# A change to a kernel

A Trainium2 kernel in raw Bass. Each change is traced through the code before it is run; then its result is given, and at the end why.

## The inputs

From the reference program:

~~~python
D_MODEL = 2048
BATCH = 1
SEQ = 256
DEPTH = 2
N_HEADS = 16
HEAD_DIM = D_MODEL // N_HEADS
BRANCH = N_HEADS * HEAD_DIM
PLE_DIM = 256
ROPE_THETA = 10000.0
SB_Q_BLOCK = 128
MOBA_BLOCK = 256
MOBA_TOPK = 3
MOBA_Q_CHUNK = 64
N_A = DEPTH // 2
N_B = DEPTH - N_A
DEEPNORM_ALPHA = (2.0 * DEPTH) ** 0.25
DEEPNORM_BETA = (8.0 * DEPTH) ** -0.25
LN_EPS = 1e-5
NEG_BIG = -1e30
kernel_name = 'yoco_stickbreak_moba_hybrid'
_drawn_inputs = setup_inputs
def setup_inputs(seed: int = 0) -> dict:
    key = jax.random.key(seed)
    ks = jax.random.split(key, 13)
    f32 = jnp.float32
    def nrm(k, shape, scale):
        return jax.random.normal(k, shape, f32) * scale
    return {
        'x': nrm(ks[0], (BATCH, SEQ, D_MODEL), 1.0),
        'p': nrm(ks[1], (DEPTH, BATCH, SEQ, PLE_DIM), 1.0),
        'w_in_a': nrm(ks[2], (N_A, D_MODEL, 4 * BRANCH), D_MODEL ** -0.5),
        'w_out_a': nrm(ks[3], (N_A, BRANCH, D_MODEL), BRANCH ** -0.5 * DEEPNORM_BETA),
        'w_kv': nrm(ks[4], (D_MODEL, 2 * BRANCH), D_MODEL ** -0.5),
        'ln_kv_g': 1.0 + nrm(ks[5], (D_MODEL,), 0.02),
        'ln_kv_b': nrm(ks[6], (D_MODEL,), 0.02),
        'w_in_b': nrm(ks[7], (N_B, D_MODEL, 2 * BRANCH), D_MODEL ** -0.5),
        'w_out_b': nrm(ks[8], (N_B, BRANCH, D_MODEL), BRANCH ** -0.5 * DEEPNORM_BETA),
        'ln_g': 1.0 + nrm(ks[9], (DEPTH, D_MODEL), 0.02),
        'ln_b': nrm(ks[10], (DEPTH, D_MODEL), 0.02),
        'w_ple': nrm(ks[11], (DEPTH, PLE_DIM, D_MODEL), PLE_DIM ** -0.5),
        'w_ple_gate': nrm(ks[12], (DEPTH, D_MODEL, D_MODEL), D_MODEL ** -0.5),
    }
def setup_inputs(seed=0):
    import zlib
    import numpy as np
    out = dict(_drawn_inputs(seed))
    spreads = {}
    factors = {'ln_kv_g': 8.0, 'ln_kv_b': 8.0}
    for name, (base, spread) in spreads.items():
        noise = np.random.default_rng([zlib.crc32(name.encode()), seed]).standard_normal(out[name].shape)
        drawn = base * np.exp(spread * noise) if base else spread * noise
        out[name] = jnp.asarray(drawn.astype(out[name].dtype))
    for name, factor in factors.items():
        out[name] = (out[name] * factor).astype(out[name].dtype)
    return out
~~~

## The kernel

This version passes the check below. Parts that the changes do not touch are left out, as marked.

~~~python
import math
from contextlib import ExitStack
import concourse.bass as bass
import numpy as np
from concourse import mybir
F32 = mybir.dt.float32
F32R = mybir.dt.float32r
BF16 = mybir.dt.bfloat16
ALU = mybir.AluOpType
ACT = mybir.ActivationFunctionType
AX = mybir.AxisListType
P = 128
NEG = -1e30
LN_EPS = 1e-5
COLS = 512
PIECE_K = 2
# ... lines 17 to 19 left out
def build(nc, xt, x, pt, w_in_a, w_out_a, w_kv, w_in_b, w_out_b, w_ple, w_ple_gate,
          ln_rows, ln_cols, rope, out):
    D, T = xt.shape
    TT = T // P
# ... lines 24 to 26 left out
    G = D // COLS
    PC = KT // PIECE_K
# ... lines 29 to 32 left out
    SC = 3 * P
# ... lines 34 to 54 left out
    S_OUT = [PC, PC + 4 * G]
    S_GATE = [PC + G, PC + 5 * G]
    S_X2 = PC + 2 * G
    S_KV = PC + 3 * G
    FIRST_ROWS = PC - PIECE_K
    OUT_ORDER = ([(c, j) for c in (0, 1) for j in range(FIRST_ROWS)]
                 + [(c, j) for c in (0, 1) for j in range(FIRST_ROWS, PC)]
                 + [(c, j) for c in range(2, G) for j in range(PC)])
    with ExitStack() as ctx:
        def sb(name, shape, dt=F32):
            return ctx.enter_context(nc.sbuf_tensor(name, [P, *shape], dt))
        def sem(name):
            return ctx.enter_context(nc.semaphore(name))
        raw = sb("raw", [RAWS, PIECE_K, COLS])
        w_hi = sb("w_hi", [SPLITS, PIECE_K, COLS], F32R)
        w_lo = sb("w_lo", [SPLITS, PIECE_K, COLS], F32R)
# ... lines 71 to 83 stand in the diff
        future = sb("future", [P], BF16)
        cos_sin = sb("cos_sin", [2, TT, HALF])
        ln_col = sb("ln_col", [3, 2, KT])
        stats = sb("stats", [TT, G, 6])
        moments = sb("moments", [TT, 2])
        var_eps = sb("var_eps", [TT])
        minus_half = sb("minus_half", [TT])
        rstd = sb("rstd", [TT])
        shift = sb("shift", [TT])
        neg_max = sb("neg_max", [2, 2 * TT])
        row_sum = sb("row_sum", [2, 2 * TT])
        acc = ctx.enter_context(nc.psum_tensor("acc", [P, 4 * COLS], F32))
        aux = ctx.enter_context(nc.psum_tensor("aux", [P, 4 * COLS], F32))
        x2_spill = nc.dram_tensor("x2_spill", [T, D], F32).ap()
        tokens = "p (t n) -> p t n"
        qn, kn, vn_a, zn_a = (big0[:, i * TT * COLS:(i + 1) * TT * COLS].rearrange(tokens, t=TT)
                              for i in range(4))
        q_all = big0[:, :].rearrange("p (h t) -> p h t", t=T)
        sz_all = big1[:, :].rearrange("p (h t) -> p h t", t=T)
        x_raw = big1[:, :].rearrange("p (k t) -> p k t", t=T)
        res = [big1[:, :].rearrange(tokens, t=TT), big0[:, :].rearrange(tokens, t=TT)]
        ple = [big0[:, :].rearrange(tokens, t=TT), big1[:, :].rearrange(tokens, t=TT)]
        HT = HG * T
        kT = heads[:, 0:HT].rearrange("p (h t) -> p h t", t=T)
        qT = heads[:, HT:2 * HT].rearrange("p (h t) -> p h t", t=T)
        prob = heads[:, 2 * HT:2 * HT + 4 * SC].rearrange("p (b h c) -> p b h c", b=2, c=SC)
        gt = heads[:, 2 * HT + 4 * SC:].rearrange("p (h t) -> p h t", t=T)
        gain = heads[:, 0:D]
        offset = heads[:, D:2 * D]
        rope_tmp = heads[:, 0:HT].rearrange("p (t h d) -> p t h d", t=TT, d=DH)
        roped_out = heads[:, 2 * HT:3 * HT].rearrange("p (t h d) -> p t h d", t=TT, d=DH)
        roped_rows = heads[:, 2 * HT:3 * HT].rearrange(tokens, t=TT)
        stage_kt = stage[:, :].rearrange("p (k t) -> p k t", t=T)
        stage_tn = stage[:, :].rearrange(tokens, t=TT)
        p_raw = stage[:, 0:PIECE_K * T].rearrange("p (k t) -> p k t", t=T)
        p_act = act0[:, :, KT - PIECE_K:KT, :]
        aux_b = aux[:, :].rearrange("p (b n) -> p b n", n=COLS)
        aux_kt = [aux[:, 0:HT].rearrange("p (k t) -> p k t", t=T),
                  aux[:, HT:2 * HT].rearrange("p (k t) -> p k t", t=T)]
        def acc_of(parity):
            if isinstance(parity, int):
                return acc[:, parity * 2 * COLS:(parity + 1) * 2 * COLS].rearrange(tokens, t=TT)
            return acc[:, bass.ts(parity, 2 * COLS)].rearrange(tokens, t=TT)
        def quarter(ap, c):
            return ap[:, HG * c:HG * c + HG] if isinstance(c, int) else ap[:, bass.ds(c * HG, HG)]
        def columns(ap, c):
            return ap[:, :, COLS * c:COLS * c + COLS] if isinstance(c, int) else ap[:, :, bass.ts(c, COLS)]
        def scores_of(b):
            return aux_b[:, 2 * b:2 * b + 2, 0:SC]
        w_landed = [sem(f"dma_w_landed{i}") for i in range(RAWS)]
        x_landed = [sem(f"dma_x_landed{i}") for i in range(PC)]
        tables_landed = sem("dma_tables_landed")
        res_landed = [sem(f"dma_res_landed{i}") for i in range(G)]
        p_landed = sem("dma_p_landed")
        ln_rows_landed = sem("dma_ln_rows_landed")
        x2_spilled = sem("dma_x2_spilled")
        out_stored = sem("dma_out_stored")
        consts_done = sem("pool_consts_done")
        rstd_done = sem("pool_rstd_done")
        gained = sem("pool_gained")
        x1_ready = sem("pool_x1_ready")
        q_group_ready = sem("pool_q_group_ready")
        hi_ready = sem("act_hi_ready")
        act_hi = sem("act_operand_hi")
        p_hi = sem("act_p_hi")
        qT_ready = sem("act_qT_ready")
        kT_ready = sem("act_kT_ready")
        abs_done = sem("act_abs_done")
        exp_done = sem("act_exp_done")
# ... lines 153 to 158 stand in the diff
        normed_1 = sem("act_normed_1")
        lo_ready = sem("dve_lo_ready")
        act_ready = sem("dve_operand_ready")
        p_ready = sem("dve_p_ready")
        chunk_evac = sem("dve_chunk_evac")
# ... lines 164 to 169 stand in the diff
        neg_max_ready = sem("dve_neg_max_ready")
        inv_ready = sem("dve_inv_ready")
        probs_ready = sem("dve_probs_ready")
        stats_done = sem("dve_stats_done")
        moments_done = sem("dve_moments_done")
        var_done = sem("dve_var_done")
        shift_done = sem("dve_shift_done")
        normed_0 = sem("dve_normed_0")
        full_ready = sem("dve_full_ready")
        x2_sum = sem("dve_x2_sum")
        x2_ready = sem("dve_x2_ready")
        piece_used = sem("pe_piece_used")
        tile_0_done = sem("pe_tile_0_done")
        qT_psum = sem("pe_qT_psum")
        kT_psum = sem("pe_kT_psum")
        scores_ready = sem("pe_scores_ready")
        cum_ready = sem("pe_cum_ready")
# ... lines 187 to 193 left out
        def _(sp):
            def load(n, r, matrix, j, c):
                rows = matrix[j * PIECE_K * P:(j + 1) * PIECE_K * P, :]
                cols = rows[:, c * COLS:(c + 1) * COLS] if isinstance(c, int) else rows[:, bass.ts(c, COLS)]
                if not isinstance(n, int) or n >= RAWS:
                    sp.wait_ge(lo_ready, n - RAWS + 1)
                sp.dma_start(raw[:, r % RAWS], cols.rearrange("(k p) n -> p k n", p=P)) \
                    .then_inc(w_landed[r % RAWS], 16)
            def load_chunk(n, base, matrix, c):
                for j in range(PC):
                    load(n + j, (base + j) % SPLITS, matrix, j, c)
            wa = w_in_a[0]
            for j in range(PC):
                sp.dma_start(x_raw[:, PIECE_K * j:PIECE_K * (j + 1), :],
# ... lines 208 to 211 left out
            with sp.Fori(0, G - 1) as g:
# ... lines 213 to 219 left out
            def load_out_ple_gate(layer, w_out):
# ... lines 221 to 225 left out
                with sp.Fori(0, G) as c:
                    load_chunk(c * PC + N_GATE[layer], N_GATE[layer], w_ple_gate[layer], c)
            load_out_ple_gate(0, w_out_a[0])
            with sp.Fori(0, 2 * G) as c:
                load_chunk(c * PC + N_Q, N_Q, w_in_b[0], c)
            with sp.Fori(0, G) as g:
                n = g * (2 * PC) + N_KV
                load_chunk(n, N_KV, w_kv, g)
                load_chunk(n + PC, N_KV, w_kv, g + G)
            load_out_ple_gate(1, w_out_b[0])
            with sp.Fori(0, G - 1) as c:
                sp.wait_ge(x2_ready, c + (G + 1))
                sp.dma_start(out[:, bass.ts(c, COLS)].rearrange("(t p) n -> p t n", p=P),
                             columns(res[1], c)).then_inc(out_stored, 16)
            for t in range(TT):
                sp.wait_ge(x2_ready, 2 * G + t)
                sp.dma_start(out[t * P:(t + 1) * P, (G - 1) * COLS:], columns(res[1], G - 1)[:, t]) \
                    .then_inc(out_stored, 16)
            sp.wait_ge(out_stored, 16 * (G - 1 + TT))
        @block.gpsimd
        def _(pool):
            for ap, value in ((ident, 0.0), (neg_upper, -1.0), (neg_ones, -1.0), (past, 1.0),
                              (not_past, 0.0), (future, 0.0), (minus_half, -0.5)):
                nc.gpsimd.memset(ap[:, :], value).then_inc(consts_done, 1)
            pool.wait_ge(consts_done, 7)
            for ap, op, fill, step, mult in ((ident, ALU.not_equal, 1.0, -1, 1),
                                             (neg_upper, ALU.is_ge, 0.0, -1, 1),
                                             (past, ALU.is_gt, 0.0, 1, -1),
                                             (not_past, ALU.is_gt, NEG, 1, -1),
                                             (future, ALU.is_ge, NEG, -1, 1)):
                nc.gpsimd.affine_select(out=ap[:, :], in_=ap[:, :], compare_op=op, fill=fill, base=0,
                                        pattern=[[step, P]], channel_multiplier=mult) \
                    .then_inc(consts_done, 1)
            pool.wait_ge(consts_done, 8)
            nc.gpsimd.tensor_copy(ident16[:, :], ident[:, :]).then_inc(consts_done, 1)
            def load_res(layer, src):
                for c in range(G):
                    pool.dma_start(columns(res[layer], c),
                                   src[:, c * COLS:(c + 1) * COLS].rearrange("(t p) n -> p t n", p=P)) \
                        .then_inc(res_landed[c], 16)
            def load_p(layer):
                pool.dma_start(p_raw, pt[layer].rearrange("(k p) t -> p k t", p=P)).then_inc(p_landed, 16)
            def load_ln_rows(layer):
                for i, row in enumerate((gain, offset)):
                    pool.dma_start(row, ln_rows[layer, i:i + 1, :].broadcast_to((P, D))) \
                        .then_inc(ln_rows_landed, 16)
            def inverse_std(k):
                pool.wait_ge(var_done, k + 1)
                nc.gpsimd.tensor_tensor(rstd[:, :], var_eps[:, :], minus_half[:, :], ALU.pow) \
                    .then_inc(rstd_done, 1)
            def gain_and_offset(layer):
                pool.wait_ge(ln_rows_landed, 32 * (layer + 1))
                for c in range(G):
                    x1 = columns(res[layer], c)
                    row = lambda r: r[:, c * COLS:(c + 1) * COLS].unsqueeze(1).broadcast_to((P, TT, COLS))
                    pool.wait_ge(lnT_psum, (2 * G if layer else 0) + c + 1)
                    nc.gpsimd.tensor_tensor(x1, x1, row(gain), ALU.mult).then_inc(gained, 1)
                    pool.wait_ge(gained, layer * G + c + 1)
                    nc.gpsimd.tensor_tensor(x1, x1, row(offset), ALU.add).then_inc(x1_ready, 1)
            pool.wait_ge(act_ready, PC)
# ... lines 286 to 292 stand in the diff
            inverse_std(0)
            gain_and_offset(0)
            with pool.Fori(0, G) as c:
                pool.wait_ge(x2_ready, c + 1)
                pool.dma_start(x2_spill[:, bass.ts(c, COLS)].rearrange("(t p) n -> p t n", p=P),
                               columns(res[0], c)).then_inc(x2_spilled, 16)
            inverse_std(1)
            with pool.Fori(0, G) as g:
                pool.wait_ge(qT_ready, g + (G + 1))
                pool.wait_ge(scores_ready, g * 2 + 2 * G)
                nc.gpsimd.tensor_copy(qT[:, :, :], quarter(q_all, g)).then_inc(q_group_ready, 1)
            pool.wait_ge(q_group_ready, G)
            pool.wait_ge(x2_spilled, 16 * G)
            load_res(1, x2_spill)
            pool.wait_ge(act_ready, S_KV + G)
            load_p(1)
            pool.wait_ge(act_ready, S_OUT[1] + G)
# ... lines 310 to 313 left out
        def _(act):
            def split(n, r):
                act.wait_ge(w_landed[r % RAWS], n * 4 + (16 - 4 * (r % RAWS)))
                if not isinstance(n, int) or n >= SPLITS:
                    act.wait_ge(piece_used, n - SPLITS + 1)
                nc.scalar.activation(w_hi[:, r], raw[:, r % RAWS], ACT.Copy).then_inc(hi_ready, 1)
            def pieces(n, base, after=None, count=PC, before=None):
                for j in range(count):
                    for step in (before or {}).get(j, ()):
                        step()
                    if not isinstance(n, int) or n + j + SPLITS < PIECES:
                        split(n + (j + SPLITS), (base + j) % SPLITS)
                    for step in (after or {}).get(j, ()):
                        step()
            def operand_hi(dst, src, c):
                nc.scalar.activation(quarter(dst[:, 0], c), src, ACT.Copy).then_inc(act_hi, 1)
            def copy_qT(k, dst):
                act.wait_ge(qT_psum, k + 1)
                nc.scalar.activation(dst, aux_kt[0], ACT.Copy, scale=SCALE).then_inc(qT_ready, 1)
            def copy_kT(k):
                act.wait_ge(kT_psum, k + 1)
                nc.scalar.activation(kT, aux_kt[1], ACT.Copy).then_inc(kT_ready, 1)
            def exp_abs(k, b):
                act.wait_ge(scores_ready, k * 2 + (b + 1))
                nc.scalar.activation(prob[:, b], scores_of(b), ACT.Abs).then_inc(abs_done, 1)
                act.wait_ge(abs_done, k * 2 + (b + 1))
                nc.scalar.activation(prob[:, b], prob[:, b], ACT.Exp, scale=-1.0).then_inc(exp_done, 1)
            def log_1p(k):
# ... lines 342 to 347 stand in the diff
            def silu_z(k, dst, src):
                act.wait_ge(zT_psum, k + 1)
                nc.scalar.activation(dst, src, ACT.Silu).then_inc(sz_ready, 1)
            def gated_hi(k, c):
                act.wait_ge(gated, k + 1)
                operand_hi(act1, gt, c)
            def silu_z_group(k):
                act.wait_ge(act_ready, k + S_OUT[0])
                silu_z(k, gt, aux[:, :].rearrange("p (b s n) -> p b s n", b=2, s=2)[:, :, 1])
            def softmax_exp(k, b):
                act.wait_ge(neg_max_ready, (k - G) * 2 + (b + 1))
                for t in range(TT):
                    for h in range(2):
                        lo, hi = (0, P) if t == 0 else (P, SC)
                        i = 2 * t + h
                        last = nc.scalar.activation(prob[:, b, h, lo:hi], aux_b[:, 2 * b + h, lo:hi], ACT.Exp,
                                                    bias=neg_max[:, b, i:i + 1],
                                                    accum_out=row_sum[:, b, i:i + 1])
                last.then_inc(probs_raw, 1)
            def copy_probsT(k, b):
                act.wait_ge(probsT_psum, (k - G) * 2 + (b + 1))
                nc.scalar.activation(prob[:, b], scores_of(b), ACT.Copy).then_inc(w_ready, 1)
            for j in range(PC):
                act.wait_ge(x_landed[j], 16)
                part = slice(PIECE_K * j, PIECE_K * (j + 1))
                nc.scalar.activation(act0[:, 0, part], x_raw[:, part], ACT.Copy).then_inc(act_hi, 1)
                split(j, j)
            def after_k(k):
# ... lines 376 to 382 stand in the diff
                return {2: [lambda: silu_z_group(k)], 3: [lambda: gated_hi(k, k)]}
            pieces(0, 0)
            pieces(PC, 0, after_k(0))
            with act.Fori(0, G - 1) as g:
                n = g * (4 * PC) + 2 * PC
                pieces(n, 0, after_v(g))
                pieces(n + PC, 0, after_z(g))
                pieces(n + 2 * PC, 0, gate_group(g))
                pieces(n + 3 * PC, 0, after_k(g + 1))
            pieces(N_OUT[0] - 2 * PC, 0, after_v(G - 1))
            pieces(N_OUT[0] - PC, 0, after_z(G - 1))
            def split_p(layer):
                act.wait_ge(p_landed, 16 * (layer + 1))
                act.wait_ge(piece_used, N_OUT[layer])
                nc.scalar.activation(p_act[:, 0], p_raw, ACT.Copy).then_inc(p_hi, 1)
            def ple_out(layer, c):
                act.wait_ge(piece_used, N_PLE[layer] + c + 1)
                src = (aux if c < 2 else acc)[:, (c % 2) * 2 * COLS:(c % 2 + 1) * 2 * COLS]
                nc.scalar.activation(columns(ple[layer], c), src.rearrange(tokens, t=TT), ACT.Copy) \
                    .then_inc(ple_evac, 1)
            def normalise(k, src, dst):
                act.wait_ge(shift_done, k + 1)
                nc.scalar.activation(dst[:, 1], src[:, 1], ACT.Identity, bias=shift[:, 1:2],
# ... lines 406 to 409 left out
            def sigmoid_gate(layer, c, parity):
                act.wait_ge(piece_used, c * PC + (N_GATE[layer] + PC))
# ... lines 412 to 419 left out
            def out_ple_gate(layer, after_out):
# ... lines 421 to 436 left out
                if layer:
                    for t in range(TT):
                        act.wait_ge(*((tile_0_done, LAYERS + 1) if t == 0 else (piece_used, PIECES)))
# ... lines 440 to 469 left out
        def _(dve):
            def split(n, r):
                dve.wait_ge(hi_ready, n + 1)
                nc.vector.tensor_tensor(w_lo[:, r], raw[:, r % RAWS], w_hi[:, r].bitcast(F32), ALU.subtract) \
                    .then_inc(lo_ready, 1)
            def pieces(n, base, after=None, count=PC, before=None):
                for j in range(count):
                    for step in (before or {}).get(j, ()):
                        step()
                    if not isinstance(n, int) or n + j + SPLITS < PIECES:
                        split(n + (j + SPLITS), (base + j) % SPLITS)
                    for step in (after or {}).get(j, ()):
                        step()
            def operand_lo(s, dst, src, c):
                dve.wait_ge(act_hi, s + 1)
                nc.vector.tensor_tensor(quarter(dst[:, 1], c), src, quarter(dst[:, 0], c).bitcast(F32),
                                        ALU.subtract).then_inc(act_ready, 1)
            def evacuate(n_end, parity, dst):
                dve.wait_ge(piece_used, n_end)
                nc.vector.tensor_scalar(dst, acc_of(parity), 1.0, None, ALU.mult).then_inc(chunk_evac, 1)
            def softplus(k, b):
                dve.wait_ge(ln_done, k * 2 + (b + 1))
                nc.vector.scalar_tensor_tensor(out=prob[:, b], in0=scores_of(b), scalar=0.0, in1=prob[:, b],
                                               op0=ALU.max, op1=ALU.add).then_inc(sp_raw, 1)
                dve.wait_ge(sp_raw, k * 2 + (b + 1))
                for h in range(2):
                    diagonal = prob[:, b, h].rearrange("p (s c) -> p s c", c=P)[:, 0:3:2]
# ... lines 497 to 502 stand in the diff
                o = aux[:, :].rearrange("p (b s n) -> p b s n", b=2, s=2)[:, :, 0]
                nc.vector.tensor_tensor(gt.rearrange("p (b h) t -> p b (h t)", b=2), o,
                                        sz.rearrange("p (b h) t -> p b (h t)", b=2), ALU.mult).then_inc(gated, 1)
            def gated_lo(k, c, s):
                operand_lo(s, act1, gt, c)
            for j in range(PC):
                dve.wait_ge(act_hi, j + 1)
                part = slice(PIECE_K * j, PIECE_K * (j + 1))
                nc.vector.tensor_tensor(act0[:, 1, part], x_raw[:, part], act0[:, 0, part].bitcast(F32),
                                        ALU.subtract).then_inc(act_ready, 1)
# ... lines 513 to 520 stand in the diff
            pieces(0, 0, chunk_end(0, 0, qn))
# ... lines 522 to 534 stand in the diff
                r = columns(res[layer], c)
                nc.vector.scalar_tensor_tensor(out=r, in0=r, scalar=ALPHA, in1=acc_of(c % 2),
                                               op0=ALU.mult, op1=ALU.add).then_inc(chunk_evac, 1)
                dve.wait_ge(chunk_evac, C_OUT[layer] + c + 1)
                statistics(r, c)
            def add_last_residual(layer):
                c = G - 1
                dve.wait_ge(res_landed[c], 16 * (layer + 1))
                r = columns(res[layer], c)
                for t, (done, count, added) in enumerate((
                        (tile_0_done, layer + 1, tile_0_added),
                        (piece_used, N_PLE[layer], chunk_evac))):
                    dve.wait_ge(done, count)
                    nc.vector.scalar_tensor_tensor(out=r[:, t], in0=r[:, t], scalar=ALPHA, in1=acc_of(c % 2)[:, t],
                                                   op0=ALU.mult, op1=ALU.add).then_inc(added, 1)
                    dve.wait_ge(added, layer + 1 if t == 0 else C_OUT[layer] + G)
                    stat = nc.vector.bn_stats(stats[:, t, c, :], r[:, t])
# ... lines 552 to 557 left out
            def find_shift(k):
# ... lines 559 to 565 left out
                nc.vector.scalar_tensor_tensor(out=shift[:, :], in0=moments[:, :, 0], scalar=-1.0, in1=rstd[:, :],
                                               op0=ALU.mult, op1=ALU.mult).then_inc(shift_done, 1)
                dve.wait_ge(shift_done, k + 1)
            def normalise(src, dst):
                nc.vector.tensor_scalar(dst[:, 0], src[:, 0], rstd[:, 0:1], shift[:, 0:1],
                                        ALU.mult, ALU.add).then_inc(normed_0, 1)
            def full_quarter(k, c, pair, which, s):
                dve.wait_ge(lnT_psum, k + 1)
                dve.wait_ge(act_ready, s)
                for i in range(HG):
# ... lines 576 to 579 left out
                    last = nc.vector.tensor_scalar(stage_kt[:, i], aux_kt[pair][:, i], g, b, ALU.mult, ALU.add)
# ... lines 581 to 583 left out
            def split_p(layer):
                dve.wait_ge(p_hi, layer + 1)
                nc.vector.tensor_tensor(p_act[:, 1], p_raw, p_act[:, 0].bitcast(F32), ALU.subtract) \
                    .then_inc(p_ready, 1)
            def add_ple(layer, c):
# ... lines 589 to 592 left out
                nc.vector.tensor_tensor(stage_tn, stage_tn, columns(ple[layer], c), ALU.mult).then_inc(chunk_evac, 1)
# ... lines 594 to 597 left out
                else:
                    nc.vector.tensor_tensor(stage_tn, r, stage_tn, ALU.add).then_inc(x2_sum, 1)
                    dve.wait_ge(x2_sum, e + 1)
                    nc.vector.tensor_scalar(r, stage_tn, 1.0, None, ALU.mult).then_inc(x2_ready, 1)
# ... lines 602 to 604 left out
            def out_ple_gate(layer, after_out):
# ... lines 606 to 624 left out
                if layer:
# ... lines 626 to 628 left out
                    for t in range(TT):
                        r, gate = columns(res[1], c)[:, t], stage_tn[:, t]
                        dve.wait_ge(sig_ready, 2 * G + t)
                        nc.vector.tensor_tensor(gate, gate, columns(ple[1], c)[:, t], ALU.mult) \
# ... lines 633 to 636 left out
            def rotate(n_end, parity):
                dve.wait_ge(piece_used, n_end)
# ... lines 639 to 641 left out
                nc.vector.tensor_tensor(roped_out[:, :, :, 0:HALF], first, cos, ALU.mult)
                nc.vector.tensor_tensor(roped_out[:, :, :, HALF:DH], second, cos, ALU.mult)
                nc.vector.tensor_tensor(rope_tmp[:, :, :, 0:HALF], second, sin, ALU.mult).then_inc(rope_mul, 1)
                nc.vector.tensor_tensor(rope_tmp[:, :, :, HALF:DH], first, sin, ALU.mult).then_inc(chunk_evac, 1)
            def rotate_end(k, c_evac):
                dve.wait_ge(rope_mul, k + 1)
                dve.wait_ge(chunk_evac, c_evac)
                nc.vector.tensor_tensor(roped_out[:, :, :, 0:HALF], roped_out[:, :, :, 0:HALF],
                                        rope_tmp[:, :, :, 0:HALF], ALU.subtract)
# ... lines 651 to 664 left out
            pieces(N_Z, N_Z, chunk_end(N_Z, 0, v_or_z[:, :, :]))
            with dve.Fori(1, G) as c:
                n = c * PC + N_Z
                pieces(n, N_Z, chunk_end(n, c % 2, v_or_z[:, :, :]))
# ... lines 669 to 671 left out
            def row_max(k, b):
                dve.wait_ge(scores_ready, k * 2 + (b + 1))
                for t, (lo, hi) in enumerate(((0, P), (P, SC))):
                    last = nc.vector.tensor_reduce(out=neg_max[:, b, 2 * t:2 * t + 2],
                                                   in_=aux_b[:, 2 * b:2 * b + 2, lo:hi],
                                                   axis=AX.X, op=ALU.max, negate=True)
                last.then_inc(neg_max_ready, 1)
            def divide(k, b):
# ... lines 680 to 683 left out
                for t, (lo, hi) in enumerate(((0, P), (P, SC))):
                    part = prob[:, b, :, lo:hi]
                    last = nc.vector.tensor_tensor(
                        part, part, row_sum[:, b, 2 * t:2 * t + 2].unsqueeze(2).broadcast_to((P, 2, hi - lo)),
                        ALU.mult)
# ... lines 689 to 696 left out
            with dve.Fori(0, G - 1) as g:
                n = g * (2 * PC) + (N_KV + PC)
                pieces(n, N_KV, after_v_b(g + G) | chunk_end(n, 1, v_or_z[:, :, :]))
                pieces(n + PC, N_KV, after_k_b(g + G) | k_end(n + PC, g + 1))
            n = N_OUT[1] - PC
            pieces(n, N_KV, after_v_b(2 * G - 1) | chunk_end(n, 1, v_or_z[:, :, :]))
            out_ple_gate(1, after_k_b(2 * G - 1))
        @block.tensor
        def _(pe):
            def piece(n, r, operand, tiles, out_banks, first, final, by_token=False):
                pe.wait_ge(lo_ready, n + 1)
                order = [(i, t) for i in range(PIECE_K) for t in range(TT)]
                for i, t in sorted(order, key=lambda it: it[1]) if by_token else order:
                    hi, lo = (operand[:, s, tiles[i], t * P:(t + 1) * P] for s in range(2))
                    dst = out_banks[:, t]
                    begin, end = first and i == 0, final and i == PIECE_K - 1
                    nc.tensor.matmul(dst, hi, w_hi[:, r, i], start=begin, stop=False)
                    nc.tensor.matmul(dst, hi, w_lo[:, r, i], start=False, stop=False)
                    mm = nc.tensor.matmul(dst, lo, w_hi[:, r, i], start=False, stop=end)
                    if by_token and t == 0 and end:
                        mm.then_inc(tile_0_done, 1)
                mm.then_inc(piece_used, 1)
            def chunk(n, base, operand, parity, c, quarters=None, after=None, last=False):
                if not isinstance(c, int) or c >= 2:
                    pe.wait_ge(chunk_evac, c - 1)
                for j in range(PC):
# ... lines 723 to 726 left out
                    piece(n + j, (base + j) % SPLITS, operand, range(PIECE_K * j, PIECE_K * (j + 1)),
                          acc_of(parity), j == 0, j == PC - 1, by_token=last and j == PC - 1)
                    for step in (after or {}).get(j, ()):
                        step()
            def transposes(src, dst, signal):
                for i in range(HG):
                    for t in range(TT):
                        mm = nc.tensor.transpose(dst[:, i, t * P:(t + 1) * P], src[:, t, i * P:(i + 1) * P],
                                                 ident[:, :])
                mm.then_inc(signal, 1)
            def q_turn(k, c):
                pe.wait_ge(chunk_evac, c + 1)
                if not isinstance(k, int) or k > 0:
                    pe.wait_ge(gated, k)
                transposes(qn, aux_kt[0], qT_psum)
            def k_turn(k, c):
                pe.wait_ge(chunk_evac, c + 1)
                transposes(kn, aux_kt[1], kT_psum)
            def key_scores(k, b):
                pe.wait_ge(qT_ready, k + 1)
                pe.wait_ge(kT_ready, k + 1)
                for h in (2 * b, 2 * b + 1):
                    s = aux_b[:, h]
                    nc.tensor.matmul(s[:, 0:T], kT[:, h, 0:P], qT[:, h, :], start=True, stop=True,
                                     skip_group_check=True)
                    mm = nc.tensor.matmul(s[:, T:SC], kT[:, h, P:T], qT[:, h, P:T], start=False, stop=True,
# ... lines 753 to 767 stand in the diff
            def weigh_values(k, b, v, v_chunk):
                pe.wait_ge(w_ready, k * 2 + (b + 1))
                pe.wait_ge(chunk_evac, v_chunk + 1)
                for i in range(2):
                    head = slice((2 * b + i) * P, (2 * b + i + 1) * P)
                    o, w = aux_b[:, 2 * b, i * T:(i + 1) * T], prob[:, b, i]
                    nc.tensor.matmul(o, v[:, 0, head], w[:, 0:T], start=(i == 0), stop=True,
                                     skip_group_check=True)
                    mm = nc.tensor.matmul(o[:, P:T], v[:, 1, head], w[:, T:SC], start=False, stop=True,
                                          skip_group_check=True)
                mm.then_inc(pv_done, 1)
            def z_turn(k, c):
                pe.wait_ge(chunk_evac, c + 1)
                for i in range(HG):
                    for t in range(TT):
                        bank = aux_b[:, 2 * (i // 2) + 1]
                        at = (i % 2) * T + t * P
                        mm = nc.tensor.transpose(bank[:, at:at + P], zn_a[:, t, i * P:(i + 1) * P], ident[:, :])
                mm.then_inc(zT_psum, 1)
            def after_k(k, c):
                return {4: [lambda: q_turn(k, c - 1)]}
            def after_v(k, c):
                return {2: [lambda: k_turn(k, c - 1)], 4: [lambda: key_scores(k, 0)],
                        5: [lambda: key_scores(k, 1)]}
            def after_z(k, c):
                return {2: [lambda: cumulate(k, 0)], 3: [lambda: cumulate(k, 1)],
                        6: [lambda: weigh_values(k, 0, vn_a, c - 1)],
                        7: [lambda: weigh_values(k, 1, vn_a, c - 1)]}
            def z_step(k, c):
# ... lines 797 to 803 stand in the diff
            with pe.Fori(0, G - 1) as g:
                n = g * (4 * PC) + 2 * PC
                c = g * 4 + 2
                chunk(n, 0, act0, 0, c, after=after_v(g, c))
                chunk(n + PC, 0, act0, 1, c + 1, after=after_z(g, c + 1))
                chunk(n + 2 * PC, 0, act0, 0, c + 2, after=z_step(g, c + 1))
                chunk(n + 3 * PC, 0, act0, 1, c + 3, after=after_k(g + 1, c + 3))
            c = C_OUT[0] - 2
            chunk(c * PC, 0, act0, 0, c, after=after_v(G - 1, c))
            chunk((c + 1) * PC, 0, act0, 1, c + 1, after=after_z(G - 1, c + 1))
            def ln_turn(k, c, pair, layer, src):
                pe.wait_ge(normed_0, k + 1)
                pe.wait_ge(normed_1, k + 1)
                transposes(src if c is None else columns(src, c), aux_kt[pair], lnT_psum)
            def out_projection(layer, after_out):
                for i, (c, j) in enumerate(OUT_ORDER):
                    n = N_OUT[layer] + i
                    if j == 0:
                        pe.wait_ge(chunk_evac, C_OUT[layer] + c - 1)
                    if c == 0 and j % 2 == 0:
# ... lines 824 to 826 left out
                    for step in after_out.get(i, ()):
                        step()
            def ple_and_gate(layer):
# ... lines 830 to 838 left out
                for c in range(G):
# ... lines 840 to 842 left out
                    banks = acc_of(c % 2) if c >= 2 else \
                        aux[:, c * 2 * COLS:(c + 1) * 2 * COLS].rearrange(tokens, t=TT)
# ... lines 845 to 878 left out
            def k_turn_b(k):
                pe.wait_ge(roped, k + 1)
                pe.wait_ge(gated, k)
                transposes(roped_rows, aux_kt[1], kT_psum)
            def query_scores(k, b):
                pe.wait_ge(kT_ready, k + 1)
                pe.wait_ge(q_group_ready, (k - G) + 1)
                for h in (2 * b, 2 * b + 1):
                    s, first = aux_b[:, h], True
                    for dst, lhs, rhs in ((s[:, 0:P], qT[:, h, 0:P], kT[:, h, 0:P]),
                                          (s[:, P:SC], qT[:, h, P:T], kT[:, h, :]),
                                          (s[:, 0:P], ident16[:, :], future[:, :]),
                                          (s[:, T:SC], ident16[:, :], future[:, :])):
                        mm = nc.tensor.matmul(dst, lhs, rhs, start=first, stop=True, skip_group_check=True)
                        first = False
                mm.then_inc(scores_ready, 1)
            def probs_turn(k, b):
                pe.wait_ge(probs_ready, (k - G) * 2 + (b + 1))
                for i in range(2):
                    for s in range(3):
                        mm = nc.tensor.transpose(aux_b[:, 2 * b + i, s * P:(s + 1) * P],
                                                 prob[:, b, i, s * P:(s + 1) * P], ident[:, :])
# ... lines 901 to 928 left out
def kernel(x, p, w_in_a, w_out_a, w_kv, ln_kv_g, ln_kv_b, w_in_b, w_out_b, ln_g, ln_b, w_ple, w_ple_gate):
# ... lines 930 to 940 left out
    arrays = {
        "xt": np.ascontiguousarray(x[0].T),
# ... lines 943 to 959 left out
~~~

## The check

Each version is built for the chip and then run in the instruction-level simulator with its race detector on. The run must end, and the outputs must be finite and agree with the reference within bounds. A version can fail by a data race, a semaphore race, a deadlock, NaN or inf, wrong values, a read of memory that it has not written, or a refusal by the build. The simulator fills memory that was never written with NaN and refuses most reads of bytes that still belong to an earlier tile.

## Change 1, to the kernel above

~~~diff
--- before.py
+++ after.py
@@ -71,13 +71,15 @@
         act0 = sb("act0", [2, KT, T], F32R)
         act1 = sb("act1", [2, KT, T], F32R)
         big0 = sb("big0", [TT * D])
+        big1_at = nc.sbuf_base
         big1 = sb("big1", [TT * D])
+        sp_parts = nc.alloc_sbuf_tensor_at("sp_parts", [P, 2, 2, 2, SC], F32R, offset=big1_at)
         heads = sb("heads", [3 * HG * T + 2 * 2 * SC])
         v_or_z = sb("v_or_z", [TT, COLS])
         stage = sb("stage", [HG * T])
         ident = sb("ident", [P])
-        neg_upper = sb("neg_upper", [P])
-        neg_ones = sb("neg_ones", [P])
+        neg_upper = sb("neg_upper", [P], F32R)
+        neg_ones = sb("neg_ones", [P], F32R)
         past = sb("past", [P])
         ident16 = sb("ident16", [P], BF16)
         not_past = sb("not_past", [P], BF16)
@@ -153,6 +155,7 @@
         ln_done = sem("act_ln_done")
         probs_raw = sem("act_probs_raw")
         w_ready = sem("act_w_ready")
+        sp_hi = sem("act_sp_hi")
         sz_ready = sem("act_sz_ready")
         ple_evac = sem("act_ple_evac")
         sig_ready = sem("act_sig_ready")
@@ -164,6 +167,7 @@
         tile_0_added = sem("dve_tile_0_added")
         sp_raw = sem("dve_sp_raw")
         sp_ready = sem("dve_sp_ready")
+        sp_lo = sem("dve_sp_lo")
         gated = sem("dve_gated")
         rope_mul = sem("dve_rope_mul")
         roped = sem("dve_roped")
@@ -286,7 +290,7 @@
             load_p(0)
             pool.dma_start(cos_sin[:, :, :, :], rope).then_inc(tables_landed, 16)
             pool.dma_start(ln_col[:, :, :, :], ln_cols).then_inc(tables_landed, 16)
-            pool.wait_ge(gated, 1)
+            pool.wait_ge(cum_ready, 2 * G)
             load_res(0, x)
             pool.wait_ge(act_ready, S_OUT[0] + G)
             load_ln_rows(0)
@@ -342,6 +346,9 @@
                 for b in range(2):
                     act.wait_ge(exp_done, k * 2 + (b + 1))
                     nc.scalar.activation(prob[:, b], prob[:, b], ACT.Ln, bias=1.0).then_inc(ln_done, 1)
+            def softplus_hi(k, b):
+                act.wait_ge(sp_ready, k * 2 + (b + 1))
+                nc.scalar.activation(sp_parts[:, 0, b], prob[:, b], ACT.Copy).then_inc(sp_hi, 1)
             def stick_weights(k, b):
                 act.wait_ge(cum_ready, k * 2 + (b + 1))
                 nc.scalar.activation(prob[:, b], scores_of(b), ACT.Exp).then_inc(w_ready, 1)
@@ -376,7 +383,8 @@
                 return {4: [lambda: copy_qT(k, qT)]}
             def after_v(k):
                 return {2: [lambda: copy_kT(k)], 4: [lambda: exp_abs(k, 0)],
-                        5: [lambda: exp_abs(k, 1), lambda: log_1p(k)]}
+                        5: [lambda: exp_abs(k, 1), lambda: log_1p(k)],
+                        6: [lambda: softplus_hi(k, 0)], 7: [lambda: softplus_hi(k, 1)]}
             def after_z(k):
                 return {2: [lambda: stick_weights(k, 0)], 3: [lambda: stick_weights(k, 1)]}
             def gate_group(k):
@@ -497,6 +505,10 @@
                     last = nc.vector.tensor_tensor(diagonal, diagonal,
                                                    past[:, :].unsqueeze(1).broadcast_to((P, 2, P)), ALU.mult)
                 last.then_inc(sp_ready, 1)
+            def softplus_lo(k, b):
+                dve.wait_ge(sp_hi, k * 2 + (b + 1))
+                nc.vector.tensor_tensor(sp_parts[:, 1, b], prob[:, b], sp_parts[:, 0, b].bitcast(F32),
+                                        ALU.subtract).then_inc(sp_lo, 1)
             def gate_group(k, c, sz):
                 dve.wait_ge(sz_ready, k + 1)
                 dve.wait_ge(pv_done, k * 2 + 2)
@@ -513,8 +525,11 @@
                 split(j, j)
             def chunk_end(n, parity, dst):
                 return {PC - 1: [lambda: evacuate(n + PC, parity, dst)]}
-            def after_v(k):
-                return {5: [lambda: softplus(k, 0)], 6: [lambda: softplus(k, 1)]}
+            def v_steps(k, n):
+                return {5: [lambda: softplus(k, 0)], 6: [lambda: softplus(k, 1)],
+                        7: [lambda: softplus_lo(k, 0), lambda: evacuate(n + PC, 0, vn_a)]}
+            def z_steps(k, n):
+                return {0: [lambda: softplus_lo(k, 1)]} | chunk_end(n, 1, zn_a)
             def gate_steps(k):
                 return {2: [lambda: gate_group(k, k, gt)], 3: [lambda: gated_lo(k, k, k + S_OUT[0])]}
             dve.wait_ge(consts_done, 13)
@@ -522,13 +537,13 @@
             pieces(PC, 0, chunk_end(PC, 1, kn))
             with dve.Fori(0, G - 1) as g:
                 n = g * (4 * PC) + 2 * PC
-                pieces(n, 0, after_v(g) | chunk_end(n, 0, vn_a))
-                pieces(n + PC, 0, chunk_end(n + PC, 1, zn_a))
+                pieces(n, 0, v_steps(g, n))
+                pieces(n + PC, 0, z_steps(g, n + PC))
                 pieces(n + 2 * PC, 0, gate_steps(g) | chunk_end(n + 2 * PC, 0, qn))
                 pieces(n + 3 * PC, 0, chunk_end(n + 3 * PC, 1, kn))
             n = N_OUT[0] - 2 * PC
-            pieces(n, 0, after_v(G - 1) | chunk_end(n, 0, vn_a))
-            pieces(n + PC, 0, chunk_end(n + PC, 1, zn_a))
+            pieces(n, 0, v_steps(G - 1, n))
+            pieces(n + PC, 0, z_steps(G - 1, n + PC))
             def add_residual(layer, c, used):
                 dve.wait_ge(piece_used, N_OUT[layer] + used)
                 dve.wait_ge(res_landed[c], 16 * (layer + 1))
@@ -753,15 +768,13 @@
                                           skip_group_check=True)
                 mm.then_inc(scores_ready, 1)
             def cumulate(k, b):
-                pe.wait_ge(sp_ready, k * 2 + (b + 1))
+                pe.wait_ge(sp_lo, k * 2 + (b + 1))
                 for i, h in enumerate((2 * b, 2 * b + 1)):
-                    s, sp = aux_b[:, h], prob[:, b, i]
-                    for dst, lhs, rhs in ((s[:, 0:T], neg_upper, sp[:, 0:T]),
-                                          (s[:, P:T], neg_ones, sp[:, T:SC]),
-                                          (s[:, T:SC], neg_upper, sp[:, T:SC]),
-                                          (s[:, 0:P], ident16, not_past),
-                                          (s[:, T:SC], ident16, not_past)):
-                        rhs = rhs[:, :]
+                    s, (hi, lo) = aux_b[:, h], (sp_parts[:, part, b, i] for part in range(2))
+                    for dst, lhs, rhs in ((s[:, 0:SC], neg_upper, hi), (s[:, 0:SC], neg_upper, lo),
+                                          (s[:, P:T], neg_ones, hi[:, T:SC]), (s[:, P:T], neg_ones, lo[:, T:SC]),
+                                          (s[:, 0:P], ident16, not_past[:, :]),
+                                          (s[:, T:SC], ident16, not_past[:, :])):
                         mm = nc.tensor.matmul(dst, lhs[:, :], rhs, start=False, stop=True,
                                               skip_group_check=True)
                 mm.then_inc(cum_ready, 1)
@@ -797,7 +810,8 @@
                 return {2: [lambda: z_turn(k, c)]}
             pe.wait_ge(consts_done, 3)
             for _ in range(WARM_UPS):
-                nc.tensor.matmul(aux[:, 0:P], neg_ones[:, :], neg_ones[:, :], start=True, stop=True)
+                ones = neg_ones[:, :].bitcast(F32)
+                nc.tensor.matmul(aux[:, 0:P], ones, ones, start=True, stop=True)
             pe.wait_ge(consts_done, 13)
             chunk(0, 0, act0, 0, 0, quarters=S_X)
             chunk(PC, 0, act0, 1, 1, after=after_k(0, 1))
~~~

### Trace

1. Hunks in order.
- Allocation: `big1_at = nc.sbuf_base` is taken before `big1`; `sp_parts` [P,2,2,2,384] F32R is placed at that offset; `neg_upper` and `neg_ones` become F32R.
- Semaphores: `sp_hi` (ACT) and `sp_lo` (DVE) are added.
- Pool: the wait before `load_res(0, x)` goes from `gated` 1 to `cum_ready` 2*G.
- ACT: `softplus_hi` is defined and put in V slots 6 and 7.
- DVE: `softplus_lo` is defined. `v_steps` and `z_steps` replace `after_v` and the `chunk_end` uses of the V and Z chunks.
- PE: `cumulate` waits for `sp_lo` and runs six matmuls per head instead of five; the warm-ups bitcast `neg_ones` to F32.

2. Size and shape. `big1` is TT*D = 2*2048 floats, 16384 bytes. `sp_parts` is 2*2*2*384*4 = 12288 bytes, so it fits inside `big1` if `sbuf_base` is the offset `big1` then receives. The preceding tensors printed (`act0`, 2*16*256*4 = 32768 bytes; `big0`, 16384) leave no odd alignment gap. `sp_parts[:, 0, b]` is [P,2,384], the shape of `prob[:, b]`; `sp_parts[:, part, b, i]` is [P,384]. The two-item generator unpacks into `hi, lo`. The behaviour of `alloc_sbuf_tensor_at` is not printed; nothing on the page contradicts the placement.

3. Who else uses the `big1` bytes? The views are `x_raw`, `sz_all`, `res[0]` and `ple[1]`. The last uses of `x_raw` are the ACT Copy and the DVE subtract that increments `act_ready`, eight times. Could ACT write `sp_parts` before DVE has finished those reads? `softplus_hi(0,0)` waits for `sp_ready` 1, which follows `ln_done`, then `scores_ready`, then PE work on `act0` gated by `act_ready`. The reads are therefore behind a semaphore chain. `sz_all` and `ple[1]` belong to later phases.

4. `res[0]` is filled by DMA over the same bytes. With the old `gated` 1, the load would have landed on live `sp_parts` in groups 1 to 3. The new count: `cumulate` runs for k = 0..3 and b = 0,1, giving 8 increments, and G = 2048/512 = 4, so 2*G = 8 is exactly the last. That increment sits on the last matmul; the Trainium skill's TensorE page states that MATMULs complete in program order, so earlier reads are done too. ACT and DVE writes precede it through `sp_hi` and `sp_lo`. Did `gated` 1 also protect something? `x_raw` is covered by the earlier `act_ready` PC wait, and the new wait comes later than the first gate's own `cumulate`.

5. Can that later wait hang Pool? `rstd` and the first residual are needed only from the out projection. `cum_ready` 8 comes in the last Z chunk, whose PE instructions need nothing from `res[0]`. `load_p(0)` and the tables are issued before it. No cycle appears.

6. Slot timing, first group, k=0, V chunk n=16. The initial `split(j, j)` for eight pieces and n+SPLITS reuse fit SPLITS = 8. ACT slot j waits `piece_used` n+j+1.
- Slot 5: ACT does `exp_abs(0,1)` and both Ln; DVE slot 5 waits `ln_done` 1 and sets `sp_ready` 1.
- Slot 6: ACT splits first, then waits `sp_ready` 1 and sets `sp_hi` 1. DVE slot 6 needs that split's `hi_ready` and `ln_done` 2 from ACT's slot 5, then sets `sp_ready` 2.
- Slot 7: ACT splits, waits `sp_ready` 2, sets `sp_hi` 2. DVE splits, waits `sp_hi` 1, sets `sp_lo` 1, evacuates V on `piece_used` 24.
- Z slot 0: DVE waits `hi_ready` 33, which ACT gives after PE piece 24; that piece's split was made in V slot 0. DVE then waits `sp_hi` 2 and sets `sp_lo` 2.
PE reaches `cumulate(0,0)` after Z piece 2 and `cumulate(0,1)` after piece 3, whose splits were made in V. ACT reaches `stick_weights` in Z slots 2 and 3, after both `sp_hi`. No circular wait.

7. Middle and last trips. For k=2 the waits are `sp_ready` 5,6, `sp_hi` 5,6, `sp_lo` 5,6, `cum_ready` 5,6. For k=3 they are 7,8. The unrolled tail calls `v_steps(G-1, n)` and `z_steps(G-1, n+PC)`, matching ACT's `after_v(G-1)` and PE's tail. Each semaphore has one incrementing engine, in order.

8. Reuse across groups. Does ACT overwrite `hi` while PE reads it? ACT has passed `stick_weights(k, b)`, waiting `cum_ready` 2k+b+1, before `softplus_hi(k+1, b)`. DVE's `lo` write waits for that `sp_hi`. Does `stick_weights` overwrite `prob[:, b]` while `softplus_lo` reads it? `sp_lo` gates `cumulate`, whose `cum_ready` gates `stick_weights`; closed. DVE reading its own diagonal product passes through `sp_ready` and `sp_hi`.

9. Evacuation order. `chunk_evac` is still incremented by Q, K, V, Z in the same order. `z_steps` merges keys 0 and 7, so nothing is overwritten; `v_steps` keeps both items in slot 7.

10. Arithmetic. The old matmuls with `neg_upper` covered 0:256 and 256:384; the new one covers 0:384 in one, the same columns. `neg_ones` on `T:SC` into `P:T` is kept, twice for hi and lo. Both masks stay. The weights 0 and -1 are exact, and hi+lo restores softplus nearly to fp32. All use `start=False` on a bank whose bits `key_scores` set over 0:384, so they add. The output is 384 fp32 columns, 1536 bytes, within one 2 KiB bank.

11. PSUM overlap. DVE's reads of `scores_of(b)` end before `sp_raw`, hence before `sp_lo`, so PE's writes to banks 2b and 2b+1 are ordered after them. `stick_weights` waits `cum_ready`.

12. Operand legality. Both operands of the new matmuls are F32R, each produced as F32R: ACT Copy, DVE subtract, Pool memset and `affine_select`. The first two forms already serve `w_hi` and `w_lo`. Would the build refuse a Pool memset or `affine_select` on F32R? The Trainium skill does not say; this stays an open risk, not a finding. The bitcast warm-up uses fp32 on both sides, after `consts_done` 3, into `aux` columns that `key_scores` later starts afresh.

13. Weighing. No race, cycle or wrong column was found. The riskiest access is the `res[0]` DMA over `sp_parts`, closed by `pool.wait_ge(cum_ready, 2 * G)`. The leftover doubt is builder acceptance of F32R constants on Pool and of the fixed-offset alias. The forecast is a pass.

Verdict before the run: it passes the check (chance of passing: 77 in 100).

### Result

The version was refused by the build.

~~~text
AssertionError: memset: ap has dtype dt.float32r, which MEMSET cannot write (the compiler back end fails NEFF generation with NCC_IXCG864, an ISA check); memset a float32 bitcast of the access pattern instead, ap.bitcast(dt.float32), which fills it with the constant's float32 bits (a float32r matmul truncates the low 12 mantissa bits of whatever the tile holds)
  line 971, in kernel: build(nc, *args, out)
  line 249, in build: @block.gpsimd
  line 253, in _: nc.gpsimd.memset(ap[:, :], value).then_inc(consts_done, 1)
~~~

## Trying a fix

The message refuses a memset whose access pattern has dtype float32r. Line 253 is `nc.gpsimd.memset(ap[:, :], value)`, whose loop includes `neg_upper` and `neg_ones`; the change turned both tiles into F32R and left the loop alone. Step 12 of the trace raised this only as an open risk. A repair can fill the same bytes through a float32 view while the tiles stay F32R for `cumulate`. The values 0 and -1 have no low mantissa bits to lose. Bitcasting in the loop's tuple reaches only these two tiles; a bitcast inside the memset call would also catch the BF16 ones. `affine_select` takes the F32R `neg_upper` too, and may meet the same refusal, so its entry gets the same view. The warm-ups already bitcast.

~~~diff
--- before.py
+++ after.py
@@ -249,10 +249,11 @@
         @block.gpsimd
         def _(pool):
-            for ap, value in ((ident, 0.0), (neg_upper, -1.0), (neg_ones, -1.0), (past, 1.0),
+            for ap, value in ((ident, 0.0), (neg_upper[:, :].bitcast(F32), -1.0),
+                              (neg_ones[:, :].bitcast(F32), -1.0), (past, 1.0),
                               (not_past, 0.0), (future, 0.0), (minus_half, -0.5)):
                 nc.gpsimd.memset(ap[:, :], value).then_inc(consts_done, 1)
             pool.wait_ge(consts_done, 7)
             for ap, op, fill, step, mult in ((ident, ALU.not_equal, 1.0, -1, 1),
-                                             (neg_upper, ALU.is_ge, 0.0, -1, 1),
+                                             (neg_upper[:, :].bitcast(F32), ALU.is_ge, 0.0, -1, 1),
                                              (past, ALU.is_gt, 0.0, 1, -1),
                                              (not_past, ALU.is_gt, NEG, 1, -1),
~~~

Both Pool instructions now see float32, as before the change, and write the same bytes. The counts stay 7 memsets, five selects and one copy, so the waits for 7, 8 and 13 hold, and no space is added. The remaining risk is a later refusal or race that the early stop hid: the F32R matmuls in `cumulate`, or the alias `sp_parts` over `big1`. The semaphore chains around both look closed, so a pass is likely. Chance of passing: 84 in 100.

The patched version was refused by the build.

~~~text
DOES NOT COMPILE: [INTERNAL_ERROR] [NCC_INLA001] Unhandled exception with message: === BIR verification failed ===
Reason: Instruction output is consumed by FP32r matmult I-4439 but is not rounded to FP32r
Instruction: I-933
Opcode: TensorScalarAffineSelect
Instruction Source: (TensorScalarAffineSelect: I-933)Source Kernel "kernel:"File "kernel.py",line 261
Output index: 0
Argument AP:
Access Pattern: [[128,128],[1,128]]
Offset: 0
Memory Location: {neg_upper}@SB<0,223872>(128x512)#Internal DebugInfo: <neg_upper||[128, 128]>
~~~

### A second try, on top of the first

The run shows that the first cause was right and its patch fell short: the memset refusal is gone, but `neg_upper` was mended in the wrong way. The new message names `TensorScalarAffineSelect` I-933, which writes `neg_upper`, and FP32r matmult I-4439, which reads it. The output "is not rounded to FP32r" because the first try gave `affine_select` a float32 view. The matmul is in `cumulate`, where the change made `neg_upper` an F32R operand. A repair can give `neg_upper` only writers whose output is F32R, ordered before `cumulate`. The triangle can be built in `v_or_z`, which the printed code first writes for the second layer, and copied by ACT, whose F32R Copy already serves `w_hi`. `neg_ones` keeps the memset form that the earlier message prescribes.

~~~diff
--- before.py
+++ after.py
@@ -157,4 +157,5 @@
         w_ready = sem("act_w_ready")
         sp_hi = sem("act_sp_hi")
+        upper_ready = sem("act_upper_ready")
         sz_ready = sem("act_sz_ready")
         ple_evac = sem("act_ple_evac")
@@ -249,5 +250,5 @@
         @block.gpsimd
         def _(pool):
-            for ap, value in ((ident, 0.0), (neg_upper[:, :].bitcast(F32), -1.0),
+            for ap, value in ((ident, 0.0), (v_or_z[:, 0, 0:P], -1.0),
                               (neg_ones[:, :].bitcast(F32), -1.0), (past, 1.0),
                               (not_past, 0.0), (future, 0.0), (minus_half, -0.5)):
@@ -255,5 +256,5 @@
             pool.wait_ge(consts_done, 7)
             for ap, op, fill, step, mult in ((ident, ALU.not_equal, 1.0, -1, 1),
-                                             (neg_upper[:, :].bitcast(F32), ALU.is_ge, 0.0, -1, 1),
+                                             (v_or_z[:, 0, 0:P], ALU.is_ge, 0.0, -1, 1),
                                              (past, ALU.is_gt, 0.0, 1, -1),
                                              (not_past, ALU.is_gt, NEG, 1, -1),
@@ -391,4 +392,6 @@
             def gate_group(k):
                 return {2: [lambda: silu_z_group(k)], 3: [lambda: gated_hi(k, k)]}
+            act.wait_ge(consts_done, 13)
+            nc.scalar.activation(neg_upper[:, :], v_or_z[:, 0, 0:P], ACT.Copy).then_inc(upper_ready, 1)
             pieces(0, 0)
             pieces(PC, 0, after_k(0))
@@ -770,4 +773,5 @@
                 mm.then_inc(scores_ready, 1)
             def cumulate(k, b):
+                pe.wait_ge(upper_ready, 1)
                 pe.wait_ge(sp_lo, k * 2 + (b + 1))
                 for i, h in enumerate((2 * b, 2 * b + 1)):
~~~

`neg_upper` now has one writer, an ACT Copy into F32R, and 0 and -1 pass through it exactly. `consts_done` still reaches 13 without waiting for ACT, so no cycle forms, and `upper_ready` orders the copy before every `cumulate`. Later DVE writes of `v_or_z` follow through `piece_used`. No tile is added. The risks are that the verifier also objects to the float32 memset of `neg_ones`, or that the alias `sp_parts` hides a fault. Chance of passing: 77 in 100.

The patched version passed the check.

The run confirms the patch as a whole, though not on a chip: it cures both refusals for the check, and the float32r matmuls of the change stay. The float32 memset of `neg_ones` was accepted beside the new copy. No run tried `affine_select` with an F32R output. The left-out lines do not show whether `v_or_z` is used earlier; the run reported no race or wrong value from it. ACT now starts `pieces(0, 0)` only after `consts_done` 13, and `pe.wait_ge(upper_ready, 1)` is repeated in each `cumulate`, where the first wait suffices.

## Why change 1 failed

Two rules decide the case, and both come from the build: the first refused change 1, and the second refused the first try. A memset may not have a float32r output, though its float32 bits may feed a float32r matmul. An instruction that computes into the tensor that the matmul reads, such as the select into `neg_upper` in the first try, must itself write float32r. Before the change both constants were plain float32 and their matmuls ran in float32, so neither rule applied to the Pool loops.

On a chip. The build refuses this version, so no program exists and nothing reaches a chip.

The trace in hindsight. Step 12 went wrong. It listed the Pool memset among the instructions by which the operands are "produced as F32R", which a memset cannot do. It asked "Would the build refuse a Pool memset or `affine_select` on F32R?", then left it as "an open risk, not a finding", and step 13 forecast a pass with it open. It noted that the ACT Copy and the DVE subtract already write `w_hi` and `w_lo`, but did not count the missing precedent for the Pool instructions against the change. In the earlier kernel the printed memset loop had only F32 and BF16 targets, and no printed instruction filled an F32R tensor with a constant. The patched version passes by ending with a form that has a precedent, the ACT Copy, for the constant that is computed.

To carry over. When a change turns a constant tensor into float32r, list every instruction that writes it and check each opcode's output dtype: a memset must not write through a float32r view (a float32 view serves), while an instruction that computes into a tensor that a float32r matmul reads must have a float32r output, as an ACT Copy can.
